# A change to a kernel

A Trainium2 kernel in raw Bass. Each change is traced through the code before it is run; then its result is given, and at the end why.

## The inputs

From the reference program:

~~~python
D_MODEL = 1024
BATCH = 1
SEQ = 256
DEPTH = 2
CHUNK = 64
Q_BLOCK = 128
A_HEADS = 8
A_HEAD_DIM = 64
A_WIDTH = A_HEADS * A_HEAD_DIM
IDX_HEADS = 8
IDX_DIM = 64
TOPK_MAX = 256
B_WIDTH = 512
B_GROUPS = 8
SHORT_CONV = 3
C_WIDTH = 512
POOL_WINDOWS = (2, 4, 8, 16)
C_GROUPS = len(POOL_WINDOWS)
C_GROUP_DIM = C_WIDTH // C_GROUPS
D_HEADS = 8
D_NOPE = 64
D_ROPE = 32
D_V = 64
Q_LORA = 384
KV_LORA = 256
ROPE_BASE = 10000.0
D_FF = 2816
FFN_CONV = 3
LN_EPS = 1e-5
RMS_EPS = 1e-6
DN_ALPHA = (2 * DEPTH) ** 0.25
DN_BETA = (8 * DEPTH) ** -0.25
NEG = -1e30
EVEN_SIZES = (A_WIDTH, A_WIDTH, A_WIDTH, IDX_HEADS * IDX_DIM, IDX_DIM, IDX_HEADS,
              B_WIDTH, B_WIDTH, B_WIDTH)
EVEN_IN = sum(EVEN_SIZES)
EVEN_OUT = A_WIDTH + B_WIDTH
ODD_SIZES = (C_WIDTH, Q_LORA, KV_LORA, D_ROPE)
ODD_IN = sum(ODD_SIZES)
ODD_OUT = C_WIDTH + D_HEADS * D_V
N_EVEN = (DEPTH + 1) // 2
N_ODD = DEPTH // 2
DEPTH_2 = 1
HEAD_DIM = 64
N_HEADS_SB = 8
N_HEADS_FOX = 8
N_HEADS_MOBA = 8
def setup_inputs(seed=0):
    out = dict(first_inputs(seed))
    for name, value in second_inputs(seed + 1).items():
        if name != "x":
            out[name + "_2"] = value
    return out
def setup_inputs(seed=0):
    import zlib
    import numpy as np
    out = dict(_drawn_inputs(seed))
    spreads = {}
    factors = {'ada_b': 3.943,
     'ln_mix_g': 3.239,
     'ln_mix_b': 2.726,
     'ln_ffn_g': 3.396,
     'ln_ffn_b': 3.044,
     'q_norm_g': 8.0,
     'w_uq': 3.067,
     'kv_norm_g': 8.0,
     'norm_mix_2': 4.403,
     'norm_mlp_2': 9.459,
     'norm_final_2': 7.376}
    for name, (base, spread) in spreads.items():
        noise = np.random.default_rng([zlib.crc32(name.encode()), seed]).standard_normal(out[name].shape)
        drawn = base * np.exp(spread * noise) if base else spread * noise
        out[name] = __import__('jax').numpy.asarray(drawn.astype(out[name].dtype))
    for name, factor in factors.items():
        out[name] = (out[name] * factor).astype(out[name].dtype)
    return out
~~~

## The kernel

This version passes the check below. Parts that the changes do not touch are left out, as marked.

~~~python
from contextlib import ExitStack
import numpy as np
import concourse.bass as bass
from concourse import mybir
ALU = mybir.AluOpType
ACT = mybir.ActivationFunctionType
AX = mybir.AxisListType
F32 = mybir.dt.float32
F32R = mybir.dt.float32r
P = 128
S = 256
TT = S // P
D = 1024
KD = D // P
# ... lines 15 to 18 left out
D_FF = 2816
NB_FF = D_FF // P
# ... lines 21 to 38 left out
UC = 256
CHUNKW = KD * UC
AC = 512
MOD_BLOCKS = 6 * D // AC
CONST_AT = {}
def shape_constants():
# ... lines 45 to 55 left out
        inside = (back >= 0) & (back < w)
        bands.append(inside / w - np.eye(P))
        bands.append(inside[:, 0:PAD] / np.minimum(s[:, 0:PAD] + 1, w) - np.eye(P)[:, 0:PAD])
        bands.append(((P + back)[:, 0:PAD] < w) / w)
    parts = {
        "ident": np.eye(P),
        "ones": np.ones((P, P)),
        "suffix": (t >= s).astype(np.float32),
        "past_T": np.concatenate([np.where(t < s, 0.0, NEG), zero, np.where(t < s, 0.0, NEG)], 1),
        "causal": np.concatenate([zero, causal], 1),
        "chunk": np.concatenate([zero, chunk], 1),
        "dist_chunk": np.concatenate([t - s + P, np.abs(t - s) - BIG * (chunk < 0) * -1.0], 1),
        "dist_causal": np.concatenate([t - s + P, np.where(s <= t, t - s, BIG)], 1),
        "rope": cs,
        "bands": np.concatenate(bands, 1),
    }
    at = 0
    cols = []
    for name, a in parts.items():
        CONST_AT[name] = (at, at + a.shape[1])
        at += a.shape[1]
        cols.append(a.astype(np.float32))
    return np.ascontiguousarray(np.concatenate(cols, 1))
N_CONST = shape_constants().shape[1]
N_BAND = P + 2 * PAD
N_KEPT = N_CONST - len(WINDOWS) * N_BAND
DSA, MLA, FOX, MOBA = range(4)
ATT_SET = {DSA: 0, MLA: 0, FOX: 0, MOBA: 1}
def build(nc, W, consts, out):
    units = []
    def unit(name, src, c0, n, nkt):
        units.append(dict(name=name, width=nkt * n, n=n, nkt=nkt, src=src, c0=c0, kind="cols"))
        return len(units) - 1
    def slot(g):
        return CHUNKW // 2 * (g // 2 % 2) if units[g]["width"] <= CHUNKW // 2 and units[g]["name"] != "ffn2" else 0
    def before(g):
        a, w = slot(g), units[g]["width"]
        p = g - 2
        while p >= 0 and not (slot(p) < a + w and a < slot(p) + units[p]["width"]):
# ... lines 95 to 101 stand in the diff
    G_QKV = {DSA: [unit("qkv", ev_in, UC * j, UC, KD) for j in range(6)]}
    G_CX = []
    for b in range(4):
        G_CX.append(len(units))
        units.append(dict(name="cx", width=CHUNKW, src=ev_in, c0=(2632 + P * b, 3144 + P * b), kind="pair"))
    G_BG = [unit("bg", ev_in, 2120 + UC * j, UC, KD) for j in range(2)]
    G_EO = [unit("ev_out", W["ev_w_out"][0], UC * j, UC, KD) for j in range(4)]
    def ffn_units(f, w_up, nb, half):
        g0 = len(units)
        for b in range(nb):
            if half:
                units.append(dict(name="ffn", width=CHUNKW, src=w_up, c0=(P * b, half + P * b), kind="pair"))
            else:
                units.append(dict(name="ffn2", width=KD * P, n=P, nkt=KD, src=w_up, c0=P * b, kind="cols"))
        return g0
    FFN_G0 = [ffn_units(0, W["ffn_w_up"][0], NB_FF, D_FF)]
    G_Z = [unit("z", od_in, 512, 256, KD), unit("z", od_in, 768, 256, KD), unit("z", od_in, 1024, 160, KD)]
    G_U = [unit("u", od_in, UC * j, UC, KD) for j in range(2)]
    uq = W["w_uq"][0].rearrange("k (h c) -> k h c", h=HEADS)
    ukv = W["w_ukv"][0].rearrange("k (h c) -> k h c", h=HEADS)
    def head_unit(name, src, h0, nh, c0, nc_, nkt):
        units.append(dict(name=name, width=nkt * nh * nc_, n=nh * nc_, nh=nh, hc=nc_, h0=h0, c0=c0, nkt=nkt,
                          src=src, kind="heads"))
        return len(units) - 1
    G_QR = head_unit("qr", uq, 0, 8, 64, 32, 3)
    G_QN, G_KN = [], []
    for j in range(2):
        G_QN.append(head_unit("qn", uq, 4 * j, 4, 0, 64, 3))
        G_KN.append(head_unit("kn", ukv, 4 * j, 4, 0, 64, 2))
    G_VV = [head_unit("vv", ukv, 4 * j, 4, 64, 64, 2) for j in range(2)]
    G_OO = [unit("od_out", W["od_w_out"][0], UC * j, UC, KD) for j in range(4)]
    FFN_G0.append(ffn_units(1, W["ffn_w_up"][1], NB_FF, D_FF))
    G_F = unit("f", w2in, 3072, P, KD)
    G_QKV[FOX] = [unit("qkv", w2in, 1536 + UC * j, UC, KD) for j in range(6)]
    G_QKV[MOBA] = [unit("qkv", w2in, 3080 + UC * j, UC, KD) for j in range(6)]
    G_QKVS = [unit("qkv", w2in, UC * j, UC, KD) for j in range(6)]
    G_GATE = [unit("gate", w2in, 4616 + UC * j, UC, KD) for j in range(12)]
    G_LIFT = {}
    BRANCHES = (1, 2, 0)
# ... lines 141 to 143 left out
    G_WO = [unit("out2", W["w_out_2"][0], UC * j, UC, KD) for j in range(4)]
    FFN_G0.append(ffn_units(2, W["w_up_2"][0], NB_FF2, 0))
    NU = len(units)
    FFN_NB = [NB_FF, NB_FF, NB_FF2]
    FFN_D0 = [0, NB_FF, 2 * NB_FF]
# ... lines 149 to 155 left out
    def att_turns(a):
        for h in range(HEADS):
            turn(("score", a, h), h % 4)
            turn(("tr", a, h), h % 4)
            if h % 2 == 0:
                turn(("pv", a, h // 2), 6 if a == DSA else 6 + h // 2 % 2)
# ... lines 162 to 174 left out
    att_turns(DSA)
# ... lines 176 to 180 left out
    ffn_turns(0)
    turn(("modc", 1, 0), 6)
    ht_turns(2)
    for half in range(2):
        turn(("modr", 1, 0, half), half)
    turn("latT0", 0)
    turn("latT1", 1)
    turn("latT2", 6)
    turn("krT", 7)
    for i in range(2):
        turn(f"band{i}", 6 + i)
    for i in range(2):
        turn(f"mix{i}", 6 + i)
    turn("qrT", 3)
    att_turns(MLA)
    turn(("modc", 1, 1), 7)
    turn(("last", 1), 3)
    ht_turns(3)
    ffn_turns(1)
    ht_turns(4)
    turn("ccol", 6)
    att_turns(FOX)
    att_turns(MOBA)
    for st in range(HEADS + 2):
        if st < HEADS:
            turn(("z", st), st % 2)
        if 1 <= st <= HEADS:
            turn(("sfx", st - 1), 2 + (st - 1) % 2)
        if st >= 2 and st % 2 == 0:
            turn(("pv", "stick", st // 2 - 1), 6 + (st // 2 - 1) % 2)
    turn(("last", 2), 3)
    ht_turns(5)
    ffn_turns(2)
    ctx = ExitStack()
    with ctx:
        def sb(name, shape, dt=F32):
            return ctx.enter_context(nc.sbuf_tensor(name, shape, dt))
        def sem(name):
            return ctx.enter_context(nc.semaphore(name))
# ... lines 220 to 226 stand in the diff
        hh = sb("h_hi", [P, KD, S], F32R)
        hl = sb("h_lo", [P, KD, S], F32R)
        hf = sb("h_full", [P, KD, S])
        yh = sb("y_hi", [P, KD, S], F32R)
        yl = sb("y_lo", [P, KD, S], F32R)
        att = sb("att", [P, 2, 3072])
        ada1 = sb("ada1", [P, CHUNKW])
        cst = sb("consts", [P, N_KEPT])
        work = sb("work", [P, 3072])
        grow = sb("gate_rows", [P, 2, D])
        cols = sb("cols", [P, 512])
        small = sb("small", [P, 256])
        def C(name):
            return cst[:, CONST_AT[name][0]:CONST_AT[name][1]]
        ident, ones = C("ident"), C("ones")
        ada = [att[:, 1, 0:CHUNKW], ada1[:, :], att[:, 0, 0:CHUNKW], accg[:, 4 * D:4 * D + CHUNKW]]
        kiT = att[:, 1, 2304:2560]
        hff = hf[:, :, :].rearrange("p k t -> p (k t)")
        qiT = hf[:, 0:4, :]
        ybc = hf[:, 0:4, :]
        def qT(a):
            return att[:, a, 0:1024].rearrange("p (b t) -> p b t", b=4)
        def kT(a):
            return att[:, a, 1024:2048].rearrange("p (b t) -> p b t", b=4)
        def vv(a):
            return att[:, a, 2048:3072].rearrange("p (t n) -> p t n", t=TT)
        lnrow = att[:, 0, 0:2 * D].rearrange("p (a n) -> p a n", a=2)
        xn = att[:, 1, 0:TT * D].rearrange("p (t n) -> p t n", t=TT)
        mixed = att[:, 1, 0:2 * S].rearrange("p (k t) -> p k t", k=2)
        stage = [work[:, P * i:P * (i + 1)] for i in range(4)]
        stage_c = work[0:KD, 512:512 + P]
        PCOLS = 101
        ev_conv = cols[:, 0:12]
        pool_scale = cols[:, 12:16]
        q_gain = cols[:, 16:19]
        kv_gain = cols[:, 19:21]
        mix_gain = cols[:, 21:29]
        mlp_gain = cols[:, 29:37]
        modT = cols[:, 37:37 + 64].rearrange("p (l j) -> p l j", l=2)
# ... lines 266 to 286 left out
        wi = small[:, 64:80]
        top8 = small[:, 80:88]
        bnst = small[:, 168:216].rearrange("p (t a) -> p t a", t=2)
        mv = small[:, 112:116].rearrange("p (t a) -> p t a", t=2)
        var = small[:, 116:120]
        rstd = small[:, 120:124]
        ssq = small[:, 124:126]
        half_neg = small[:, 216:220]
        ccol = small[:, 128:144].rearrange("p (t h) -> p t h", t=2)
        bfor = small[0:8, 144:145]
        table_scratch = small[:, 152:153]
        fold = small[:, 220:228]
        sqs = small[:, 164:168]
        zrow = accg[:, 0:1344].rearrange("p (t n) -> p t n", t=TT)
        urow = accg[:, 1344:2368].rearrange("p (t n) -> p t n", t=TT)
        bandm = accg[:, 2368:2368 + 4 * N_BAND].rearrange("p (g n) -> p g n", g=4)
        pooled = accg[:, 3008:4032].rearrange("p (g n) -> p g n", g=4)
        qrow = work[:, 1536:2048].rearrange("p (t n) -> p t n", t=TT)
        rt = [work[:, 2048:2176], work[:, 2176:2304]]
        qrot = work[:, 2304:2816].rearrange("p (t n) -> p t n", t=TT)
        krot = work[:, 2816:3072].rearrange("p (t n) -> p t n", t=TT)
        pool_w = ada1[:, 0:512].rearrange("p (g n) -> p g n", g=4)
        qrT = att[:, 1, 0:512].rearrange("p (b t) -> p b t", b=2)
        krT = att[:, 1, 512:768]
        sq_scr = att[:, 1, 768:768 + Q_LORA]
        latn = att[:, 1, 1152:1152 + 1280].rearrange("p (t n) -> p t n", t=TT)
        downf = down[:, :, :, :].rearrange("p a b n -> p (a b n)")
        lat_h = downf[:, 0:1280].rearrange("p (k t) -> p k t", k=5)
        lat_l = downf[:, 1280:2560].rearrange("p (k t) -> p k t", k=5)
        gates = accg[:, :].rearrange("p (k t) -> p k t", k=24)
        o_h = [yh[:, 0:4, :], yh[:, 4:8, :], downf[:, 0:1024].rearrange("p (k t) -> p k t", k=4)]
        o_l = [yl[:, 0:4, :], yl[:, 4:8, :], downf[:, 1024:2048].rearrange("p (k t) -> p k t", k=4)]
        f_t = [hf[0:8, i, :] for i in range(4)]
        spare_h, spare_l = (a[:, 4:8, :].rearrange("p k t -> p (k t)") for a in (yh, yl))
        act_spare = yh[:, 2, :], yl[:, 2, :]
        SPARE = [sum((NB_FF, NB_FF)[:f + 1]) - 1 for f in range(2)]
        def down_home(d):
            if d in SPARE:
                return spare_h, spare_l
            return down[:, d % 2, 0, :], down[:, d % 2, 1, :]
# ... lines 327 to 333 stand in the diff
        hi_up, lo_up, hi_dn, lo_dn = sem("hi_up"), sem("lo_up"), sem("hi_dn"), sem("lo_dn")
        down_done = sem("down_done")
        c_in, stage_in, const_in, x_in, ln_in, pw_in, out_done = (sem(n) for n in (
            "c_in", "stage_in", "const_in", "x_in", "ln_in", "pool_w_in", "out_done"))
        grow_in = [sem(f"gate_rows_in{i}") for i in range(2)]
        dve_chain, act_chain, pool_chain = sem("dve_chain"), sem("act_chain"), sem("pool_chain")
        cond_exp, ada_acc = sem("cond_exp"), sem("ada_acc")
        mod_done, mod_row, gate_rows = sem("mod_done"), sem("mod_row"), sem("gate_rows")
        gate_sum, gate_copied = sem("gate_sum"), sem("gate_copied")
        row_ready, h_hi, x_scaled, x_ready = (sem(n) for n in ("row_ready", "h_hi", "x_scaled", "x_ready"))
        h_lo_pool, h_lo_dve = sem("h_lo_pool"), sem("h_lo_dve")
        var_ready, rstd_ready = sem("var_ready"), sem("rstd_ready")
        idx_relu, wi_rows, bg_ready = sem("idx_relu"), sem("wi_rows"), sem("bg_ready")
        max_ready, exp_done, pv_done, o_hi = (sem(n) for n in ("max_ready", "exp_done", "pv_done", "o_hi"))
        cg_ready, yb_hi = sem("cg_ready"), sem("yb_hi")
        tap_done, gate_done, silu_done, prod_done, act_hi, act_lo = (sem(n) for n in (
            "tap_done", "gate_done", "silu_done", "prod_done", "act_hi", "act_lo"))
        lat_sq, lat_norm, lat_hi = sem("lat_sq"), sem("lat_norm"), sem("lat_hi")
        pool_hi, rot_ready, band_in = (sem(n) for n in ("pool_hi", "rot_ready", "band_in"))
        f_log, c_ready = sem("f_log"), sem("c_ready")
        z_ready, soft_log, w_ready = sem("z_ready"), sem("soft_log"), sem("w_ready")
        final_sq, final_gain, out_ready = sem("final_sq"), sem("final_gain"), sem("out_ready")
        gate_ready, mix_ready, mix_hi = sem("gate_ready"), sem("mix_ready"), sem("mix_hi")
        ATT_N = {DSA: 0, MLA: 1, FOX: 2, MOBA: 3, "stick": 4}
# ... lines 358 to 364 stand in the diff
            b, _, k = turns[name]
            eng.wait_ge(bank_full[b], k)
            return bank[b]
        def evacuated(eng, name):
            b, k, _ = turns[name]
            eng.wait_ge(bank_free[b], k + 1)
        def free(name):
            return bank_free[turns[name][0]]
        def unit_full(eng, g):
            eng.wait_ge(bank_full[4 + g % 2], g // 2 + 1)
            return bank[4 + g % 2]
        def unit_evacuated(eng, g):
            eng.wait_ge(bank_free[4 + g % 2], g // 2 + 1)
        def unit_free(g):
            return bank_free[4 + g % 2]
        class Chain:
            def __init__(self, eng, semaphore):
                self.eng, self.sem, self.base, self.k = eng, semaphore, 0, 0
            def mark(self, ins):
                self.k += 1
                ins.then_inc(self.sem, 1)
                return self.k
            def need(self, k):
                self.eng.wait_ge(self.sem, self.base + k)
            def __call__(self, ins):
                self.need(self.mark(ins))
            def enter(self, i, first, per):
                self.start = self.base + self.k
                self.base, self.k = i * per + (self.start - first * per), 0
            def leave(self, iterations, per):
                assert self.k == per, (self.k, per)
                self.base, self.k = self.start + iterations * per, 0
        POWERS = [("even", 0), ("even", 1), ("ffn", 0, 0), ("ffn", 0, 1), "latent", ("odd", 0), ("odd", 1), ("ffn", 1, 0),
                  ("ffn", 1, 1), ("rms", 0), ("rms", 1), ("out2", 0), ("out2", 1), ("final", 0), ("final", 1)]
        def powered(eng, name):
            eng.wait_ge(rstd_ready, POWERS.index(name) + 1)
        def highs(n, kt):
            return kt // 2 + 1 if n == 0 else 4 + KD * (n - 1) + kt + 1
        LATENT_BANKS = ((0, 2), (2, 4), (4, 5))
# ... lines 404 to 409 left out
        FILL = {DSA: halves(G_CX + G_BG, (3, 1, 2, 1, 2, 1, 1, 1)),
                MLA: [[(g, 1) for g in G_KN[1:] + G_VV], [], [(G_OO[0], (0, 1))], [], [(G_OO[0], (2, 3))], [(G_OO[0], (4,))], [], [(G_OO[0], (5,))]],
                FOX: halves(G_QKV[MOBA], (3, 1, 2, 1, 2, 1, 1, 1)), MOBA: halves(G_QKVS, (3, 1, 2, 1, 2, 1, 1, 1)),
# ... lines 413 to 417 left out
        MOD_PE = (2, 3)
# ... lines 419 to 422 left out
        SUM_ATT = [9, 10, 11, 12]
        SUM_EVEN = [13, 14, 15]
        MOD_FFN = 16
        SUM_AFTER = [MOD_FFN + NB_FF - 1 + i for i in range(3)]
        MOD_FFN1 = MOD_FFN + NB_FF + 2
        def half_at(a):
            a += 2 * len(MOD_PE) if a >= MOD_START else 0
            return a // (2 * MOD_BLOCKS), a // 2 % MOD_BLOCKS, a % 2
        def block_at(layer, j):
            i = (j + 2 * layer) % MOD_BLOCKS if layer or j < MOD_BLOCKS - 2 else j - (MOD_BLOCKS - 2)
            return slice(AC * i, AC * (i + 1))
        def summed(eng, layer, j):
            n = 2 * (MOD_BLOCKS * layer + j + 1)
            eng.wait_ge(ada_acc, n if n <= MOD_START else n - 2 * len(MOD_PE))
        block = ctx.enter_context(nc.Block())
        def rows(a):
            return a.rearrange("a (b n) -> (a b) n", n=P)
        STAGED = [(stage[0][0:12, :], rows(W["ev_conv_w"][0])), (stage[0][12:16, :], rows(W["pool_scale"])),
                  (stage[0][16:19, :], rows(W["q_norm_g"])), (stage[0][19:21, :], rows(W["kv_norm_g"])),
                  (stage[0][21:29, :], rows(W["norm_mix_2"])), (stage[0][29:37, :], rows(W["norm_mlp_2"])),
                  (stage[1], rows(W["ffn_conv_w"][0])[0:P, :]), (stage[2], rows(W["ffn_conv_w"][1])[0:P, :]),
                  (stage[3][0:4, :], rows(W["ffn_conv_w"][0])[P:132, :]),
                  (stage[3][4:8, :], rows(W["ffn_conv_w"][1])[P:132, :]),
                  (bfor, W["b_forget_2"].rearrange("a n -> n a"))]
        for a, name in enumerate(("ln_mix_g", "ln_mix_b", "ln_ffn_g", "ln_ffn_b")):
            STAGED.append((stage[3][8 + 16 * a:24 + 16 * a, :], W[name].rearrange("l (k n) -> (l k) n", n=P)))
        for layer in range(2):
            for part in range(2):
                r0, at = 24 * part, 37 + 32 * layer + 16 * part
                STAGED.append((stage[0][at:at + 16, :], rows(W["ada_b"][layer:layer + 1, P * r0:P * (r0 + 16)])))
        def ada_half(a):
            return half_of(*half_at(a))
        def half_of(layer, j, half):
            return W["ada_w"][layer][AC * half:AC * (half + 1), AC * j:AC * (j + 1)].rearrange("(t p) n -> p t n", p=P)
        def load_gates(eng, layer, w):
            eng.dma_start(grow[:, w, :], W["ada_b"][layer:layer + 1, (3 * w + 2) * D:(3 * w + 3) * D]
                          .partition_broadcast(P)).then_inc(grow_in[layer], 16)
        @block.sync
        def _(sp_):
            def load_unit(g):
# ... lines 463 to 470 stand in the diff
                        src = u["src"][:, u["c0"][a]:u["c0"][a] + P].rearrange("(t p) n -> p t n", p=P)
                        sp_.dma_start(dst[:, :, a, :], src).then_inc(landed, 16)
                elif u["kind"] == "heads":
                    nkt, n = u["nkt"], u["n"]
                    for t in range(nkt):
                        dst = raw[s][:, at + t * n:at + (t + 1) * n].rearrange("p (h c) -> p h c", h=u["nh"])
                        src = u["src"][t * P:(t + 1) * P, u["h0"]:u["h0"] + u["nh"], u["c0"]:u["c0"] + u["hc"]]
# ... lines 478 to 484 stand in the diff
                        sp_.dma_start(dst[:, a:b, :], src[:, a:b, :]).then_inc(landed, 16)
            def load_mod(e):
                if e >= 2:
                    sp_.wait_ge(mod_done, e - 1)
                s = e % 2
                dst, src = ada[2 + s].rearrange("p (t n) -> p t n", t=KD // 2), half_of(0, MOD_PE[e // 2], s)
                if e < 3:
                    sp_.dma_start(dst, src).then_inc(mod_in[s], 16)
                else:
                    for i in range(2):
                        sp_.dma_start(dst[:, 2 * i:2 * i + 2, :], src[:, 2 * i:2 * i + 2, :]).then_inc(mod_in[1 + i], 16)
            def load_ada(a):
                s = a % 2
                if a >= 2:
                    sp_.wait_ge(ada_acc, a - 1)
                sp_.dma_start(ada[s].rearrange("p (t n) -> p t n", t=KD // 2), ada_half(a)).then_inc(ada_in[s], 16)
            for a in range(MOD_START):
                load_ada(a)
                load_mod(a)
                if a == MOD_START - 2:
                    sp_.dma_start(x[:, :, :], W["x"][0].rearrange("(t p) n -> p t n", p=P)).then_inc(x_in, 16)
            for g in range(2):
                load_unit(g)
            for a in SUM_FIRST:
                load_ada(a)
            early = {G_KI: SUM_EARLY[0], G_QKV[DSA][0]: SUM_EARLY[1], G_QKV[DSA][2]: SUM_IDX, G_QKV[DSA][3]: SUM_ATT[0],
                     G_QKV[DSA][4]: SUM_ATT[1]}
            for g in range(G_KI, G_EO[-1] + 1):
                load_unit(g)
                if g in early:
                    load_ada(early[g])
                if g == G_QKV[DSA][1]:
                    i1 = CONST_AT["ones"][1]
                    sp_.dma_start(cst[:, i1:], consts[:, i1:N_KEPT]).then_inc(const_in, 16)
            for k in range(2):
                load_unit(FFN_G0[0] + k)
            def load_up(f, b, i, k):
                g0 = FFN_G0[f]
                s, u = (g0 + k) % 2, units[g0]
                sp_.wait_ge(lo_up, b + (g0 - 1))
                if u["kind"] == "pair":
                    dst = raw[s][:, :].rearrange("p (t a n) -> p t a n", t=KD, a=2)
                    for a in range(2):
                        src = u["src"][:, bass.ds(b * P + a * D_FF, P)].rearrange("(t p) n -> p t n", p=P)
                        sp_.dma_start(dst[:, :, a, :], src).then_inc(raw_in[s], 16)
                else:
                    dst = raw[s][:, 0:KD * P].rearrange("p (t n) -> p t n", t=KD)
                    for a in range(2):
                        src = u["src"][a * 512:(a + 1) * 512, bass.ds(b * P, P)].rearrange("(t p) n -> p t n", p=P)
# ... lines 534 to 539 stand in the diff
            def load_all_ffn(f):
                if f == 0:
                    load_ada(MOD_FFN)
                if f == 1:
                    sp_.wait_ge(pv_done, att_count(MLA, HEADS - 1))
                    load_ada(MOD_FFN1)
                if f > 0:
                    for k in range(2):
                        load_up(f, k, 0, k)
                load_down(f, 0, 0)
                with sp_.Fori(1, FFN_NB[f] // 2) as i:
                    for k in range(2):
                        load_up(f, 2 * i + k, i, k)
                        load_down(f, 2 * i + (k - 1), 1 - k)
                load_down(f, FFN_NB[f] - 1, 1)
            load_all_ffn(0)
            for g in G_Z + G_U[:1]:
                load_unit(g)
            load_ada(SUM_AFTER[2])
            evacuated(sp_, ("modc", 1, 0))
            sp_.dma_start(bandm, consts[:, N_KEPT:].rearrange("p (g n) -> p g n", g=4)).then_inc(band_in, 16)
            for g in G_U[1:]:
                load_unit(g)
            for g in range(G_QR, G_KN[0] + 1):
                load_unit(g)
            sp_.wait_ge(ada_acc, SUM_AFTER[2] + 1)
            sp_.dma_start(pool_w, W["pool_w"][0].rearrange("g c d -> c g d")).then_inc(pw_in, 16)
            for g in range(G_QN[1], G_OO[-1] + 1):
                load_unit(g)
            load_all_ffn(1)
            for g in range(G_F, FFN_G0[2]):
                load_unit(g)
            load_all_ffn(2)
            for tt, c, ready in ((0, slice(0, D), (row_ready, 13)), (1, slice(0, D // 2), (out_ready, 1)),
                                 (1, slice(D // 2, D), (row_ready, 14))):
                sp_.wait_ge(*ready)
                sp_.dma_start(out[0, P * tt:P * (tt + 1), c], xn[:, tt, c]).then_inc(out_done, 16)
            sp_.wait_ge(out_done, 16 * 3)
        raw_loads = [0] * len(raw_in)
        raw_need = []
        for g, u in enumerate(units):
            raw_loads[landing(g)] += 16 * (u["nkt"] if u["kind"] == "heads" else 2)
            raw_need.append(raw_loads[landing(g)])
        @block.gpsimd
        def _(pool):
            def lo_unit(g):
# ... lines 586 to 588 left out
                w = slice(slot(g), slot(g) + units[g]["width"])
                nc.gpsimd.tensor_tensor(ul[g % 2][:, w], raw_home(g)[:, w], uh[g % 2][:, w].bitcast(F32),
                                        ALU.subtract).then_inc(lo_up, 1)
            def lo_down(d):
                pool.wait_ge(hi_dn, d + 1)
                hi, lo = down_home(d)
                nc.gpsimd.tensor_tensor(lo, rawd[d % 2][:, :], hi.bitcast(F32), ALU.subtract).then_inc(lo_dn, 1)
            def power(name, src, dst, eps):
                n, w = POWERS.index(name), dst.shape[1]
                pool.wait_ge(var_ready, n + 1)
                nc.gpsimd.tensor_scalar(dst, src, eps, None, ALU.add).then_inc(pool_chain, 1)
                pool.wait_ge(pool_chain, n + 2)
                nc.gpsimd.tensor_tensor(dst, dst, half_neg[:, 0:w], ALU.pow).then_inc(rstd_ready, 1)
# ... lines 602 to 623 left out
            def ffn(f):
                g0, d0, nb = FFN_G0[f], FFN_D0[f], FFN_NB[f]
                w = units[g0]["width"]
                def body(i, k):
# ... lines 628 to 630 left out
                    nc.gpsimd.tensor_tensor(ul[s][:, 0:w], raw[s][:, 0:w], uh[s][:, 0:w].bitcast(F32),
                                            ALU.subtract).then_inc(lo_up, 1)
                    pool.wait_ge(hi_dn, b + (d0 + 2))
                    nc.gpsimd.tensor_tensor(down[:, 1 - k, 1, :], rawd[1 - k][:, :], down[:, 1 - k, 0, :].bitcast(F32),
                                            ALU.subtract).then_inc(lo_dn, 1)
# ... lines 636 to 641 left out
            for dst, src in STAGED:
                pool.dma_start(dst, src).then_inc(stage_in, 16)
# ... lines 644 to 646 left out
            for g in range(2, G_EO[-1] + 2):
# ... lines 648 to 650 left out
            lo_unit(G_EO[-1] + 2)
            h_low(1)
            lo_down(FFN_D0[0])
# ... lines 654 to 667 left out
            lo_down(FFN_D0[1])
            ffn(1)
            lo_unit(G_F + 1)
            powers(("ffn", 1), spread, LN_EPS)
            powers(("rms",), total, D * RMS_EPS)
            for g in range(G_F + 2, G_WO[-1] + 2):
# ... lines 674 to 676 left out
            lo_unit(G_WO[-1] + 2)
            lo_down(FFN_D0[2])
            ffn(2)
            powers(("final",), total, D * RMS_EPS)
        @block.scalar
        def _(act):
            link = Chain(act, act_chain)
            def hi_unit(g):
                if g >= NU:
                    return
                s, w = g % 2, slice(slot(g), slot(g) + units[g]["width"])
                act.wait_ge(raw_in[landing(g)], raw_need[g])
                if before(g) >= 0:
                    act.wait_ge(bank_full[4 + s], before(g) // 2 + 1)
                nc.scalar.activation(uh[s][:, w], raw_home(g)[:, w], ACT.Copy).then_inc(hi_up, 1)
            def hi_down(d):
# ... lines 693 to 696 left out
                nc.scalar.activation(down_home(d)[0], rawd[s][:, :], ACT.Copy).then_inc(hi_dn, 1)
            def h_high(n, columns, scale, shift):
# ... lines 699 to 717 left out
                for q in range(4):
# ... lines 719 to 721 left out
                    for i in range(2):
                        kt = 2 * q + i
                        dst, src = hh[:, kt, :], o[:, S * i:S * (i + 1)]
                        if shift is None:
                            ins = nc.scalar.activation(dst, src, ACT.Copy, scale=scale[:, kt:kt + 1])
                        else:
                            ins = nc.scalar.activation(dst, src, ACT.Identity, scale=scale[:, kt:kt + 1],
                                                       bias=shift[:, kt:kt + 1])
                        ins.then_inc(h_hi, 1)
            def evac(g, dst, scale=1.0, then=None):
                b = unit_full(act, g)
                nc.scalar.activation(dst, b[:, :].rearrange("p (k t) -> p k t", k=2), ACT.Copy, scale=scale
# ... lines 734 to 758 left out
            def attention(a, filler):
# ... lines 760 to 764 left out
                for p in range(PAIRS):
                    for h in (2 * p, 2 * p + 1):
                        evac_pt(a, h)
                    if p and a == DSA:
                        out_high(a, p - 1)
                    if p == 1 and a == DSA:
# ... lines 771 to 774 left out
                    if p and a != DSA:
# ... lines 776 to 786 left out
            def ffn(f, after_blocks=None):
                g0, d0, nb = FFN_G0[f], FFN_D0[f], FFN_NB[f]
                w = units[g0]["width"]
                half = units[g0]["kind"] == "pair"
                act0 = sum(FFN_NB[:f])
                def body(i, k, fixed):
                    b, s = 2 * i + k, (g0 + k) % 2
                    prod = bank[6][:, S * k:S * (k + 1)]
                    def act_high():
                        dst = act_spare[0] if fixed and d0 + b in SPARE else acth[k]
                        nc.scalar.activation(dst, prod, ACT.Copy).then_inc(act_hi, 1)
# ... lines 798 to 813 left out
                    elif fixed:
                        hi_unit(g0 + b + 2)
                    else:
                        act.wait_ge(raw_in[s], i * 32 + raw_need[g0 + 2 + k])
                        nc.scalar.activation(uh[s][:, 0:w], raw[s][:, 0:w], ACT.Copy).then_inc(hi_up, 1)
# ... lines 819 to 837 left out
                    elif fixed:
                        hi_down(d0 + b + 1)
                    else:
                        act.wait_ge(rawd_in[1 - k], i * 16 + (16 * ((d0 + k + 1) // 2) + 16))
                        act.wait_ge(down_done, b + d0)
                        nc.scalar.activation(down[:, 1 - k, 0, :], rawd[1 - k][:, :], ACT.Copy).then_inc(hi_dn, 1)
# ... lines 844 to 873 left out
            evac_qkv(G_QKV[DSA][0], 0, 0)
            for h in range(HEADS):
                b = full(act, ("idx", h))
                nc.scalar.activation(b[:, 0:384], b[:, 0:384], ACT.Relu).then_inc(idx_relu, 1)
                if h == 3:
                    evac_qkv(G_QKV[DSA][1], 0, 1)
            for j in range(2, 6):
                evac_qkv(G_QKV[DSA][j], 0, j)
# ... lines 882 to 905 left out
            attention(DSA, even_filler)
            load_sum(SUM_EVEN[1])
            for j, g in enumerate(G_EO):
# ... lines 909 to 912 left out
            hi_down(FFN_D0[0])
# ... lines 914 to 922 left out
            at = 0
            for g in G_Z:
                n = units[g]["n"]
                b = unit_full(act, g)
                nc.scalar.activation(zrow[:, :, at:at + n], b[:, 0:2 * n].rearrange("p (t n) -> p t n", t=TT),
# ... lines 928 to 930 left out
                at += n
# ... lines 932 to 997 left out
            hi_down(FFN_D0[1])
# ... lines 999 to 1004 left out
            unit_evacuated(act, G_F)
            hi_unit(G_F + 2)
            evac_qkv(G_QKV[FOX][0], 0, 0)
# ... lines 1008 to 1010 left out
            for j, g in enumerate(G_QKV[FOX][1:]):
                evac_qkv(g, 0, j + 1)
            attention(FOX, lambda g: evac_qkv(g, 1, g - G_QKV[MOBA][0]))
# ... lines 1014 to 1050 left out
            for g in G_WO:
                other(g)
            hi_down(FFN_D0[2])
            h_high(5, "stage", mlp_gain, None)
            ffn(2)
            for j in range(4):
                tt, c = j // 2, slice(512 * (j % 2), 512 * (j % 2 + 1))
                evacuated(act, ("acc", 2, j))
                nc.scalar.activation(hff[:, 512 * j:512 * (j + 1)], x[:, tt, c], ACT.Square, accum_out=sqs[:, j:j + 1]
# ... lines 1060 to 1064 left out
            for tt, c in ((0, slice(0, D)), (1, slice(D // 2, D))):
# ... lines 1066 to 1069 left out
        def _(pe):
# ... lines 1071 to 1086 left out
            def unit_cols(g, mh, ml, blocks=(0, P), ready=None, part=None):
                o = bank[4 + g % 2] if part else unit_begin(g)
                s, n = g % 2, units[g].get("n", UC)
                nkt = units[g].get("nkt", KD)
                for i, c in enumerate(blocks):
                    if part not in (None, i):
                        continue
                    for kt in range(nkt):
                        if ready and i == 0:
                            pe.wait_ge(*ready(kt))
                        a = slice(slot(g) + kt * n + c, slot(g) + kt * n + c + P)
# ... lines 1098 to 1100 left out
                        else:
                            mm = product(o[:, S * i:S * (i + 1)], uh[s][:, a], ul[s][:, a], mh[:, kt, :], ml[:, kt, :],
                                         kt == 0, kt == nkt - 1)
                    if i == 0:
                        pe.wait_ge(lo_up, g + 1)
                        for kt in range(nkt):
                            a = slice(slot(g) + kt * n + c, slot(g) + kt * n + c + P)
                            mm = nc.tensor.matmul(o[:, 0:S], ul[s][:, a], mh[:, kt, :], start=False, stop=kt == nkt - 1)
                if part != 0:
                    mm.then_inc(bank_full[4 + s], 1)
            def unit_rows(g, sth, stl, ready=None, order=None, part=None):
                o = bank[4 + g % 2] if part else unit_begin(g)
                s, n = g % 2, units[g].get("n", UC)
                order = order or range(units[g].get("nkt", KD))
                for tt in range(TT):
                    if part not in (None, tt):
                        continue
                    for i, kt in enumerate(order):
                        if ready and tt == 0:
                            pe.wait_ge(*ready(kt))
                        a, t = slice(slot(g) + kt * n, slot(g) + kt * n + n), slice(P * tt, P * (tt + 1))
# ... lines 1122 to 1127 left out
                    if tt == 0:
                        pe.wait_ge(lo_up, g + 1)
                        for i, kt in enumerate(order):
                            nc.tensor.matmul(c, sth[:, kt, t], ul[s][:, slot(g) + kt * n:slot(g) + kt * n + n],
# ... lines 1132 to 1134 left out
            def last_rows(g, name, sth, stl, ready=None, order=None):
                own, other, s = unit_begin(g), begin(name), g % 2
                order = order or range(KD)
                for tt in range(TT):
                    c, t = (other, own)[tt][:, 0:UC], slice(P * tt, P * (tt + 1))
                    for i, kt in enumerate(order):
                        if ready and tt == 0:
                            pe.wait_ge(*ready(kt))
                        a = slice(slot(g) + kt * UC, slot(g) + (kt + 1) * UC)
                        nc.tensor.matmul(c, sth[:, kt, t], uh[s][:, a], start=i == 0, stop=False)
                        nc.tensor.matmul(c, stl[:, kt, t], uh[s][:, a], start=False, stop=False)
                    if tt == 0:
                        pe.wait_ge(lo_up, g + 1)
                    for i, kt in enumerate(order):
                        a = slice(slot(g) + kt * UC, slot(g) + (kt + 1) * UC)
# ... lines 1150 to 1153 left out
            def second_unit(g, rows=False):
                o, s, w = unit_begin(g), g % 2, units[g].get("n", UC)
                for weight in (uh, ul):
                    if weight is ul:
                        pe.wait_ge(lo_up, g + 1)
                    for i in range(2):
                        c = o[:, w * i:w * (i + 1)] if rows else o[:, S * i:S * (i + 1)]
                        for kt in range(KD):
                            a = slot(g) + kt * w
# ... lines 1163 to 1172 left out
            def h_low_ready(n, kt):
# ... lines 1174 to 1176 left out
                elif n > 3:
                    evacuated(pe, ("ht", n, q))
                elif q < 3:
# ... lines 1180 to 1182 left out
            def first_units(n, gs, rows=False, low_last=False):
                parts = []
                for g in gs:
                    o, w = unit_begin(g), units[g].get("n", UC)
                    for i in range(TT if rows else w // P):
                        parts.append((g, o[:, w * i:w * (i + 1)] if rows else o[:, S * i:S * (i + 1)], w, i))
                if not low_last:
                    for g in gs:
                        pe.wait_ge(lo_up, g + 1)
                def multiply(part, kt, weight, h, start=False, stop=False):
                    g, o, w, i = part
                    a = slot(g) + kt * w
# ... lines 1195 to 1209 left out
                if low_last:
                    for g in gs:
                        pe.wait_ge(lo_up, g + 1)
# ... lines 1213 to 1225 left out
            def first_pair(n, g):
                unit_begin(g)
                pe.wait_ge(lo_up, g + 1)
                def multiply(u, i, kt, weight, h, start=False, stop=False):
                    a = slot(u) + kt * UC + P * i
# ... lines 1231 to 1249 left out
                pe.wait_ge(lo_up, g + 2)
# ... lines 1251 to 1266 left out
            def mod_columns(layer, parts, first=True, js=range(16)):
                name = ("modc", layer, parts[0])
                o = begin(name) if first else bank[turns[name][0]]
                for i, part in enumerate(parts):
                    for j in js:
# ... lines 1272 to 1276 left out
                        elif j % 4 == 0:
# ... lines 1278 to 1293 left out
            def late_rows(f):
                for half in range(2):
                    g = FFN_G0[f] + NB_FF - 2 + half
# ... lines 1297 to 1307 left out
            def scores(a, p):
# ... lines 1309 to 1311 left out
                one = a in (DSA, MOBA)
# ... lines 1313 to 1363 left out
            def ffn(f):
                g0, d0, nb = FFN_G0[f], FFN_D0[f], FFN_NB[f]
                n = units[g0].get("n", UC)
                act0 = sum(FFN_NB[:f])
                def up(i, k):
                    b, s = 2 * i + k, (g0 + k) % 2
                    pe.wait_ge(lo_up, b + (g0 + 1))
# ... lines 1371 to 1376 left out
                def downward(i, k, first, last, tts=range(TT)):
                    b = 2 * i + k
                    pe.wait_ge(lo_dn, b + (d0 + 1))
# ... lines 1380 to 1437 left out
            unit_cols(G_QKV[DSA][0], hh, hl)
# ... lines 1439 to 1445 left out
            for p in range(PAIRS):
# ... lines 1447 to 1455 left out
                if p == 1:
                    unit_cols(G_QKV[DSA][1], hh, hl)
            for g in G_QKV[DSA][2:4]:
                unit_cols(g, hh, hl)
            for g in G_QKV[DSA][4:6]:
                unit_rows(g, hh, hl)
            for g in G_QKV[DSA][2:4]:
                unit_evacuated(pe, g)
            pe.wait_ge(const_in, 16)
            attention(DSA, lambda g, part: unit_cols(g, hh, hl, part=part), G_QKV[DSA][4:6])
            mod_rows(0, 0)
            def even_ready(kt):
# ... lines 1468 to 1470 left out
                b, k, _ = turns["pv", DSA, kt]
                return bank_free[b], k + 1
            for g in G_EO[:-1]:
                unit_rows(g, yh, yl, order=(4, 5, 6, 7, 0, 1, 2, 3), ready=even_ready)
            last_rows(G_EO[-1], ("last", 0), yh, yl)
# ... lines 1476 to 1546 left out
            def odd_part(g, kts):
                o, s = unit_begin(g) if kts[0] == 0 else bank[4 + g % 2], g % 2
                parts = [(o[:, UC * tt:UC * (tt + 1)], slice(P * tt, P * (tt + 1))) for tt in range(TT)]
                def low_weights(kt):
                    a = slice(slot(g) + kt * UC, slot(g) + (kt + 1) * UC)
                    for c, t in parts:
                        nc.tensor.matmul(c, yh[:, kt, t], ul[s][:, a], start=False, stop=False)
                if kts[0]:
                    pe.wait_ge(lo_up, g + 1)
# ... lines 1556 to 1558 left out
                for kt in kts:
# ... lines 1560 to 1562 left out
                    a = slice(slot(g) + kt * UC, slot(g) + (kt + 1) * UC)
# ... lines 1564 to 1587 left out
            first_units(4, [G_F, G_QKV[FOX][0]])
            second_unit(G_QKV[FOX][1])
            for j, g in enumerate(G_QKV[FOX]):
# ... lines 1591 to 1603 left out
            for g in G_QKV[FOX][2:4]:
                unit_evacuated(pe, g)
            attention(FOX, projection(G_QKV[MOBA]), G_QKV[FOX][4:6])
            for g in G_QKV[MOBA][2:4]:
                unit_evacuated(pe, g)
            attention(MOBA, projection(G_QKVS), G_QKV[MOBA][4:6])
# ... lines 1610 to 1652 left out
            for g in G_WO[:-1]:
                unit_rows(g, hh, hl, ready=mixed_ready)
            last_rows(G_WO[-1], ("last", 2), hh, hl)
# ... lines 1656 to 1659 left out
        def _(dve):
            link = Chain(dve, dve_chain)
            V = nc.vector
            def modulation_add(s, kt, q, acc, out_):
                w, dst = ada[s][:, AC * q:AC * (q + 1)], out_ if kt == KD - 1 else acc
                if kt == 0:
                    return V.tensor_scalar(dst, w, cond[:, 0:1], None, ALU.mult)
                return V.scalar_tensor_tensor(dst, w, cond[:, kt:kt + 1], acc, ALU.mult, ALU.add)
# ... lines 1668 to 1715 left out
            def h_columns(n, scale, shift):
                if n == 1:
                    dve.wait_ge(lo_up, FFN_G0[0] + 1)
                def whole(q):
                    o = full(dve, ("ht", n, q))
                    for i in range(2):
                        kt = 2 * q + i
                        dst, src = hf[:, kt, :], o[:, S * i:S * (i + 1)]
                        if shift is None:
                            ins = V.tensor_scalar(dst, src, scale[:, kt:kt + 1], None, ALU.mult)
                        else:
                            ins = V.tensor_scalar(dst, src, scale[:, kt:kt + 1], shift[:, kt:kt + 1], ALU.mult, ALU.add)
# ... lines 1728 to 1792 left out
            def soft(a, h):
                o = full(dve, ("score", a, h))
                marks = []
                for tt, (c0, n) in enumerate(((0, P), (P, S))):
# ... lines 1797 to 1799 left out
                    if a == DSA:
                        ins = V.scalar_tensor_tensor(ps, distm[:, c0:c0 + n], -SLOPES[h], ps, ALU.mult, ALU.add)
                    elif a == MOBA:
                        ins = V.scalar_tensor_tensor(ps, table("dist_causal"), -SLOPES[h], ps, ALU.mult, ALU.add)
                    elif a == FOX:
# ... lines 1805 to 1828 left out
            def attention(a, between=None, middle=None):
# ... lines 1830 to 1833 left out
                for p in range(PAIRS):
                    if middle and p:
                        middle(p)
                    if p and a == DSA:
# ... lines 1838 to 1844 left out
                    if p and a != DSA:
# ... lines 1846 to 1887 left out
            def ffn(f, after_block=None):
                g0, d0, nb = FFN_G0[f], FFN_D0[f], FFN_NB[f]
                half = units[g0]["kind"] == "pair"
                act0 = sum(FFN_NB[:f])
                mod0 = (MOD_FFN, MOD_FFN1, 0)[f]
                def body(i, k, mod):
# ... lines 1894 to 1926 left out
                    hi, lo = act_spare if isinstance(b, int) and d0 + b in SPARE else (acth[k], actl[k])
# ... lines 1928 to 2059 left out
            attention(DSA, dsa_between, dsa_middle)
# ... lines 2061 to 2063 left out
            mixer_residual(G_EO, 0, ("last", 0), lambda j: [modulation_half(a, bank[7][:, :]) for a in SUM_EVEN[1:][j:j + 1]])
# ... lines 2065 to 2080 left out
            def rotate(src, dst, heads, tt):
# ... lines 2082 to 2087 left out
                link(V.tensor_tensor(dst[:, :, 0:16], a, b, ALU.subtract))
                link(V.tensor_tensor(a, x2, cos, ALU.mult))
                link(V.tensor_tensor(b, x1, sin, ALU.mult))
                return V.tensor_tensor(dst[:, :, 16:32], a, b, ALU.add)
# ... lines 2092 to 2129 left out
            rms_rows(("rms",), D ** 0.5)
            h_columns(4, mix_gain, None)
            o = unit_full(dve, G_F)
            dve.wait_ge(stage_in, 16 * len(STAGED))
            V.tensor_scalar(f_t[0], o[0:8, 0:S], bfor, None, ALU.add).then_inc(unit_free(G_F), 1)
# ... lines 2135 to 2183 left out
            mixer_residual(G_WO, None, ("last", 2), None, lambda tt: rms_rows(("out2",), 1.0, (tt,)))
# ... lines 2185 to 2189 left out
            for tt, c in ((0, slice(0, D)), (1, slice(D // 2, D))):
                V.scalar_tensor_tensor(xn[:, tt, c], x[:, tt, c], D ** 0.5, lnrow[:, 0, c], ALU.mult, ALU.mult
                                       ).then_inc(final_gain, 1)
            powered(dve, ("final", 1))
            c = slice(0, D // 2)
            link(V.tensor_scalar(rstd[:, 2:3], rstd[:, 1:2], D ** 0.5, None, ALU.mult))
# ... lines 2196 to 2201 left out
def kernel(**inputs):
# ... lines 2203 to 2212 left out
    out = nc.dram_tensor("out_0", (1, S, D), F32, kind="ExternalOutput").ap()
# ... lines 2214 to 2216 left out
~~~

## The check

Each version is built for the chip and then run in the instruction-level simulator with its race detector on. The run must end, and the outputs must be finite and agree with the reference within bounds. A version can fail by a data race, a semaphore race, a deadlock, NaN or inf, wrong values, a read of memory that it has not written, or a refusal by the build. The simulator fills memory that was never written with NaN and refuses most reads of bytes that still belong to an earlier tile. The race detector takes semaphore waits and drains, with what follows from them, as order. Queue order serves between TensorE's matmuls and transposes, except in the row-tile case below; on another engine it does not order a compute instruction's write after an earlier compute instruction's read, whatever the distance. It also counts as data races, when nothing orders them, two engines on one PSUM bank and 32-partition quadrant, reads included; two matmuls from different row tiles of one tiling mode into one bank and quadrant; and two Pool instructions in which different Q7 cores both read or both write the same 16 partitions, the cores being counted from each operand's start partition. A wait on an engine's compute instruction covers its earlier compute instructions. Most reads of SBUF or PSUM bytes last written under another tensor's name are refused, padding included.

## Change 1, to the kernel above

~~~diff
--- before.py
+++ after.py
@@ -95,7 +95,16 @@
             p -= 2
         return p
     def landing(g):
-        return 4 if g == FFN_G0[0] else g % 2 + 2 * (slot(g) > 0)
+        return 4 if g == FFN_G0[0] else 5 if third(g) else g % 2 + 2 * (slot(g) > 0)
+    def third(g):
+        return any(a <= g < z and (g - a) % 3 == 0 for a, z in ((G_QKV[DSA][0], G_EO[0]), (G_F + 2, G_WO[0])))
+    def raw_before(g):
+        a, w = slot(g), units[g]["width"]
+        for p in range(g - 1, -1, -1):
+            same = third(p) if third(g) else not third(p) and p % 2 == g % 2
+            if same and slot(p) < a + w and a < slot(p) + units[p]["width"]:
+                return p
+        return -1
     ev_in, od_in, w2in = W["ev_w_in"][0], W["od_w_in"][0], W["w_in_2"][0]
     G_QI = [unit("qi", ev_in, 1536 + UC * j, UC, KD) for j in range(2)]
     G_KI = unit("ki", ev_in, 1984, 192, KD)
@@ -220,7 +229,8 @@
         raw = [sb(f"raw{i}", [P, CHUNKW]) for i in range(2)]
         uh = [sb(f"unit_hi{i}", [P, CHUNKW], F32R) for i in range(2)]
         ul = [sb(f"unit_lo{i}", [P, CHUNKW], F32R) for i in range(2)]
-        rawd = [sb(f"raw_down{i}", [P, D]) for i in range(2)]
+        rawd_both = sb("raw_down", [P, 2 * D])
+        rawd = [rawd_both[:, D * i:D * (i + 1)] for i in range(2)]
         down = sb("down", [P, 2, 2, D], F32R)
         accg = sb("accg", [P, 6 * D])
         x = sb("x", [P, TT, D])
@@ -327,7 +337,7 @@
         bank = [ctx.enter_context(nc.psum_tensor(f"bank{i}", [P, 512], F32)) for i in range(8)]
         bank_full = [sem(f"bank_full{i}") for i in range(8)]
         bank_free = [sem(f"bank_free{i}") for i in range(8)]
-        raw_in = [sem(f"raw_in{i}") for i in range(5)]
+        raw_in = [sem(f"raw_in{i}") for i in range(6)]
         rawd_in = [sem(f"rawd_in{i}") for i in range(2)]
         ada_in = [sem(f"ada_in{i}") for i in range(2)]
         mod_in = [sem(f"mod_in{i}") for i in range(3)]
@@ -358,7 +368,7 @@
         ATT_OUT = {DSA: (yh[:, 0:4, :], yl[:, 0:4, :]), MLA: (yh[:, 4:8, :], yl[:, 4:8, :]),
                    FOX: (o_h[1], o_l[1]), MOBA: (o_h[2], o_l[2]), "stick": (o_h[0], o_l[0])}
         def raw_home(g):
-            return hff if g == FFN_G0[0] else raw[g % 2]
+            return hff if g == FFN_G0[0] else rawd_both if third(g) else raw[g % 2]
         def att_count(a, h):
             return HEADS * ATT_N[a] + h + 1
         def full(eng, name):
@@ -463,8 +473,10 @@
                 u, s, at, landed = units[g], g % 2, slot(g), raw_in[landing(g)]
                 if g == FFN_G0[0]:
                     sp_.wait_ge(bg_ready, 2)
-                elif before(g) >= 0:
-                    sp_.wait_ge(lo_up, before(g) + 1)
+                elif raw_before(g) >= 0:
+                    sp_.wait_ge(lo_up, raw_before(g) + 1)
+                if g == G_F + 2:
+                    sp_.wait_ge(lo_dn, FFN_D0[2])
                 if u["kind"] == "pair":
                     dst = raw_home(g)[:, :].rearrange("p (t a n) -> p t a n", t=KD, a=2)
                     for a in range(2):
@@ -478,7 +490,7 @@
                         sp_.dma_start(dst, src).then_inc(landed, 16)
                 else:
                     nkt, n = u["nkt"], u["n"]
-                    dst = raw[s][:, at:at + nkt * n].rearrange("p (t n) -> p t n", t=nkt)
+                    dst = raw_home(g)[:, at:at + nkt * n].rearrange("p (t n) -> p t n", t=nkt)
                     src = u["src"][:, u["c0"]:u["c0"] + n].rearrange("(t p) n -> p t n", p=P)
                     m = nkt // 2
                     for a, b in ((0, m), (m, nkt)):
@@ -534,6 +546,8 @@
                         sp_.dma_start(dst[:, 4 * a:4 * a + 4, :], src).then_inc(raw_in[s], 16)
             def load_down(f, b, k):
                 d0 = FFN_D0[f]
+                if isinstance(b, int) and b == 0:
+                    sp_.wait_ge(lo_up, max(g for g in range(FFN_G0[f]) if third(g)) + 1)
                 if not (isinstance(b, int) and d0 + b < 2):
                     sp_.wait_ge(lo_dn, b + (d0 - 1))
                 sp_.dma_start(rawd[k][:, :], FFN_DOWN[f][bass.ds(b * P, P), :]).then_inc(rawd_in[k], 16)
~~~

### Trace

1. The hunks in diff order.
 - `landing`, `third`, `raw_before`: every third unit of two ranges gets its own landing index 5, and load waits use a new predecessor.
 - `rawd_both`: the two [128,1024] `raw_down` tensors become one [128,2048], with `rawd` as its halves.
 - `raw_in`: six semaphores.
 - `raw_home`: third units live in `rawd_both`.
 - `load_unit`: waits on `raw_before`, and adds a `lo_dn` wait at `G_F + 2`.
 - The `cols` destination uses `raw_home(g)`.
 - `load_down`: the first block of each FFN waits on `lo_up`.

2. Unit numbers from the printed definitions: QI 0–1, KI 2, QKV[DSA] 3–8, CX 9–12, BG 13–14, EO 15–18, FFN0 19–40, Z 41–43, U 44–45, QR 46, QN/KN 47–50, VV 51–52, OO 53–56, FFN1 57–78, F 79, FOX 80–85, MOBA 86–91, QKVS 92–97, GATE 98–109. Lines 141–143, which must define the lift units in `G_LIFT`, are left out; WO follows them. Third units are 3, 6, 9, 12 and then 81, 84, 87, ..., 108, 111, and so on below WO.

3. Does a third unit fit its home? `cols` and `pair` units are at most 8·256 = 2048 floats wide, and `rawd_both` holds 2·1024 = 2048. The `pair` branch takes `raw_home(g)[:, :]` with 2048 columns, so units 9 and 12 rearrange exactly. No `heads` unit (46–52) is third, so the remaining `raw[s]` there is right. The total SBUF bytes are unchanged. This closes.

4. Are the first-range loads ordered? Unit 3 has no third predecessor, and `rawd_both` has had no earlier user in the printed lines. Unit 6 gives `raw_before` = 3 and waits `lo_up` 4; 9 waits 7; 12 waits 10. For the others, 4 waits for 2, 5 for 1 and 7 for 5, each the last non-third unit of its parity. `lo_up` counts units in order, and the low subtraction reads `uh[g % 2]`, which the high conversion wrote, so it follows both reads of the raw data. (The wait inside `lo_unit` is in left-out lines.) Each of these loads is full width, so only one is open on `raw_in[5]`. Closed.

5. Do the FFN down loads overwrite third units? `load_down(f, 0, 0)` passes integer `b == 0` and waits `lo_up >= max third + 1`: 13 for FFN0 and FFN1, and for FFN2 the last third unit below WO. The later down loads follow on the same issuing queue, so that wait covers them too. In the opposite direction, unit 81 waits `lo_dn >= FFN_D0[2]` = 44, and every one of the 44 earlier down blocks increments `lo_dn` after its subtraction. Later third units come after 81. Both crossings close.

6. Can these waits deadlock? At 81 SP has already issued all down blocks of FFN1 and units 79 and 80, so Pool can reach 44 without 81. At FFN2, `load_up` has already waited for units near the end of WO before `load_down(2, 0, 0)` asks for a lower lift count. No cycle is visible.

7. Do the Fori counts stay right? `raw_need[g0+2+k]` is built by the same `landing` function, so moved loads leave `raw_in[0]` and `raw_in[1]` consistently. Each trip still adds 32 per parity, and the `i * 32` term holds. Closed.

8. Narrow units remain. `slot(g)` gives `1024 * (g // 2 % 2)` for widths up to 1024, except for the `ffn2` units. The old `landing` gave the upper slot a separate semaphore, `g % 2 + 2 * (slot(g) > 0)`. The new one returns 5 for a third unit whichever slot it has. Can two narrow third units be in flight together on that one semaphore?

9. The lift operands are `o_h` and `o_l`, each of four 128-row blocks, and the gates cover three branches of 1024 columns. With UC = 256 columns per unit this indicates four units per branch of width 4·256 = 1024, numbered 110–121, with WO at 122. The defining lines are left out, so this is an inference from the shapes.

10. With those numbers, the third lifts and slots are:
 - 111: 111//2 = 55, slot 1024.
 - 114: 57, slot 1024.
 - 117: 58, slot 0.
 - 120: 60, slot 0.
 
 Load 111 overlaps full-width 108 and waits 109. Load 114 overlaps 111 and waits 112. Load 117 overlaps neither 114 nor 111, so `raw_before` is 108 and it waits only `lo_up >= 109`. Load 120 overlaps 117 and waits 118.

11. Does some other SP wait order 117 after 114 has landed? Between them SP issues 115 (upper slot, odd; predecessor 109, wait 110) and 116 (lower slot, even; predecessor 112, wait 113). So 117 is issued once unit 112 is split. That does not require unit 114 to have arrived or been converted; `hi_unit(114)` comes after `hi_unit(112)` and 113. Nothing printed closes it.

12. Counts on `raw_in[5]`: DSA gives 4·32 = 128. Units 81 to 111 are 11 loads, making 480. Unit 114 is due at 512 and 117 at 544. Each load is two DMAs of 16. ScalarE's `act.wait_ge(raw_in[landing(g)], raw_need[g])` for 114 waits for 512, while increments from 114 and 117 can both be arriving. The Trainium skill's DMA page states that completion is not FIFO per issuing engine, and that two DMAs in flight sharing one semaphore can let the earlier wait pass with data missing. So the 512 can include early increments from 117.

13. The bytes of 114 and 117 are disjoint, so the loads do not overwrite each other. The consequence is a wait that different increments can meet, and through it a ScalarE read of 114 that is not truly ordered after its load. If the semaphore race were not named first, that read would appear as a data race.

14. Forecast: capacity, the `rawd_both` handovers and the loop counts hold. The fault is the merged landing semaphore for narrow third units 114 and 117, which follows if the left-out lift widths are 1024. It is an ordering fault on every schedule as the detector sees it, so a semaphore race is expected first.

Verdict before the run: it fails with a semaphore race (chance of passing: 19 in 100).

### Result

The version failed with a semaphore race.

~~~text
SemaphoreRace: Activation (I-2114) waits for semaphore $121 raw_in5 >= 512, which can be met by SP (I-445) (incremented it to 496), SP (I-446) (incremented it to 512) and also by SP (I-454) (incremented it to 528), SP (I-455) (incremented it to 544): on hardware the wait may pass after either.
~~~

## Trying a fix

Steps 8 to 12 found this. On raw_in5, I-445 and I-446 (496, 512) are unit 114's two DMAs; I-454 and I-455 (528, 544) are 117's. ScalarE's wait for 512 likely belongs to hi_unit(114). Each slot of rawd_both needs its own landing semaphore, as raw's slots have.

~~~diff
--- before.py
+++ after.py
@@ -96,5 +96,5 @@
         return p
     def landing(g):
-        return 4 if g == FFN_G0[0] else 5 if third(g) else g % 2 + 2 * (slot(g) > 0)
+        return 4 if g == FFN_G0[0] else 5 + (slot(g) > 0) if third(g) else g % 2 + 2 * (slot(g) > 0)
     def third(g):
         return any(a <= g < z and (g - a) % 3 == 0 for a, z in ((G_QKV[DSA][0], G_EO[0]), (G_F + 2, G_WO[0])))
@@ -338,5 +338,5 @@
         bank_full = [sem(f"bank_full{i}") for i in range(8)]
         bank_free = [sem(f"bank_free{i}") for i in range(8)]
-        raw_in = [sem(f"raw_in{i}") for i in range(6)]
+        raw_in = [sem(f"raw_in{i}") for i in range(7)]
         rawd_in = [sem(f"rawd_in{i}") for i in range(2)]
         ada_in = [sem(f"ada_in{i}") for i in range(2)]
~~~

Units 111 and 114 now count on index 6, and 108, 117 and 120 on 5. Neighbours on one index overlap in bytes, so raw_before orders each load after the earlier unit's conversion. raw_need follows landing and the list length, so the counts adjust themselves. One more semaphore is needed and no SBUF. The remaining risk is a second fault in left-out lines or a tight semaphore total; the handovers through lo_up and lo_dn recount cleanly. Chance of passing: 90 in 100.

The patched version passed the check.

The run confirms that separate landing semaphores for the two halves of `rawd_both` remove the fault; the patched version was not run on a chip. The patch cures it at the price of one more semaphore. It adds no wait, so load 117 may still be in flight beside load 114, and the third home stays. The unit numbers in the tries rest on the inferred lift widths.

## Why change 1 failed

The rule comes from the message and the Trainium skill's DMA page: a wait is unsafe when increments of two in-flight DMAs can both meet it. In the passing kernel `g % 2 + 2 * (slot(g) > 0)` kept the halves on separate semaphores, and `before(g)` ordered the loads within one. On a chip the wait could pass before load 114 has fully landed: that skill page reports stale data read when two in-flight DMAs share one semaphore. Change 1 was not run on a chip.

The trace in hindsight. The forecast before the first run was right. Steps 10 to 12 decided it, and their slots, predecessor and totals recount. Step 9 rested on left-out lines for the lift widths; the totals in the message agree with its inference. Steps 4 and 11 lean on left-out lines inside `lo_unit` or on conversion order. Step 13's remark that the read would otherwise appear as a data race is a guess that neither run tests. The pass of the patched version settles the doubts on the `rawd_both` handovers and the loop counts for the simulator only.

To carry over. When DMA loads that used separate semaphores are merged onto one, check for each wait that every load it does not count is ordered after that wait, or after the increments of the loads it counts, even where their bytes are disjoint.
